# A change to a kernel

A Trainium2 kernel in raw Bass. Each change is traced through the code before it is run; then its result is given, and at the end why.

## The inputs

From the reference program:

~~~python
D_MODEL = 1024
BATCH = 1
SEQ = 256
DEPTH = 2
GRID_W = 64
CTX_LEN = 256
NORM_EPS = 1e-6
N_MOD = 6
HEAD_DIM = 64
N_Q_HEADS = 8
N_KV_HEADS = 2
GROUP = N_Q_HEADS // N_KV_HEADS
ATTN_W = N_Q_HEADS * HEAD_DIM
KV_W = N_KV_HEADS * HEAD_DIM
Q_BLOCK = 128
ROPE_THETA = 10000.0
HYENA_W = D_MODEL // 4
HYENA_SHORT = 3
HYENA_BANDS = 16
HYENA_EMB = 1 + 2 * HYENA_BANDS
HYENA_FFN = 64
HYENA_FAST_DECAY = 0.3
HYENA_SLOW_DECAY = 1.5
HYENA_TARGET = 1e-2
CONF_W = D_MODEL // 4
CONF_K = 31
N_BRANCH = 3
K_OFF = ATTN_W
HY_OFF = K_OFF + 2 * KV_W
CF_OFF = HY_OFF + 3 * HYENA_W
G_OFF = CF_OFF + 2 * CONF_W
IN_W = G_OFF + N_BRANCH * D_MODEL
N_EXPERTS = 16
N_GROUPS = 4
TOPK_GROUPS = 1
TOP_K = 2
EXPERT_FF = D_MODEL // 2
kernel_name = "hybrid_gated_attn_hyena_conformer_moe"
F32 = jnp.float32
~~~

The reference program's inputs, by name, type and shape:

~~~text
x: float32 [1, 256, 1024]
c: float32 [1, 1024]
ctx: float32 [1, 256, 1024]
c_ctx: float32 [1024]
w_mod: float32 [2, 1024, 6144]
b_mod: float32 [2, 6144]
g_norm1: float32 [2, 1024]
g_norm2: float32 [2, 1024]
w_in: float32 [2, 1024, 5120]
q_norm: float32 [2, 64]
k_norm: float32 [2, 64]
hy_short_w: float32 [2, 3, 768]
hy_short_b: float32 [2, 768]
hy_w1: float32 [2, 33, 64]
hy_b1: float32 [2, 64]
hy_w2: float32 [2, 64, 64]
hy_b2: float32 [2, 64]
hy_w3: float32 [2, 64, 512]
hy_freq: float32 [2, 64]
hy_bias: float32 [2, 256]
cf_dw_w: float32 [2, 31, 256]
cf_dw_b: float32 [2, 256]
cf_ln_g: float32 [2, 256]
cf_ln_b: float32 [2, 256]
p_attn: float32 [2, 512, 1024]
p_hyena: float32 [2, 256, 1024]
p_conv: float32 [2, 256, 1024]
w_out: float32 [2, 1024, 1024]
w_router: float32 [1024, 16]
b_router: float32 [16]
w_exp_gate: float32 [2, 16, 1024, 512]
w_exp_up: float32 [2, 16, 1024, 512]
w_exp_down: float32 [2, 16, 512, 1024]
~~~

## The kernel

This version passes the check below. Parts that the changes do not touch are left out, as marked.

~~~python
import math
from contextlib import ExitStack
import numpy as np
import concourse.bass as bass
from concourse import mybir
def shape_constants(seq, hyena_w):
    f = np.float32
    half, quarter = 32, 16
    t = np.arange(seq)
    inv = 10000.0 ** (-np.arange(0, half, 2) / half)
    row, col = (t // 64)[:, None] * inv, (t % 64)[:, None] * inv
    ang = np.concatenate([row, row, col, col], axis=-1).T
    cos, sin = np.cos(ang), np.sin(ang)
    rot = np.zeros((64, 64))
    for b in range(2):
        for i in range(quarter):
            rot[b * half + i, b * half + quarter + i] = -1.0
            rot[b * half + quarter + i, b * half + i] = 1.0
    rot2 = np.kron(np.eye(2), rot)
    theta = 2.0 * np.pi * (np.arange(seq) + 0.5) / (2 * seq)
    cc, ss = np.cos(np.outer(t, theta)), np.sin(np.outer(t, theta))
    tl = np.linspace(0.0, 1.0, seq)[:, None]
# ... lines 23 to 26 left out
    deltas = np.tile(np.linspace(lo, hi, hyena_w), 2)
# ... lines 28 to 42 left out
def hybrid_backbone(nc, A, out):
    f32, f32r, i32 = mybir.dt.float32, mybir.dt.float32r, mybir.dt.int32
    ALU, ACT, AX = mybir.AluOpType, mybir.ActivationFunctionType, mybir.AxisListType
    MUL, ADD, SUB = ALU.mult, ALU.add, ALU.subtract
    P = 128
    SEQ, D = A["x"].shape[1], A["x"].shape[2]
    DEPTH, NE, FF = A["w_mod"].shape[0], A["w_exp_gate"].shape[1], A["w_exp_gate"].shape[3]
    KT = D // P
    TOK = 2 * SEQ
    EPS = 1e-6
    UW = 256
    UE = KT * UW
    RING = 3
    BIG = 1.0e30
    NI = NE + (2 * TOK - 1) // P
    TWO_PI_HI, TWO_PI_LO, ROUND = 6.28125, 2 * math.pi - 6.28125, 1.5 * 2.0 ** 23
    PI = 3.1415925
    LAYER_SEMS = (
# ... lines 61 to 77 left out
    FIRST_GATE = len(units)
# ... lines 79 to 82 left out
    NU = len(units)
    at = {u: n for n, u in enumerate(units)}
    n_tiles = {"mod": 1, "in": 2, "gate": 2, "proj_h": 8, "proj_a": 4, "proj_c": 8, "out": 2}
# ... lines 86 to 103 left out
    def unit_view(buf, n):
        k = {"proj_h": 2, "proj_c": 2, "proj_a": 4}.get(units[n][0], KT)
        return buf[:, :].rearrange("p (k n) -> p k n", k=k)
    HEAD0 = FIRST_GATE - 1
    NH = 8
    H_SLOT = at["mod", 8]
    Q_SLOT, K_SLOT, KROT_SLOT = at["mod", 17], at["mod", 18], at["in", 4]
    U_SLOT, Y_SLOT = at["mod", 21], at["in", 7]
    ctx = ExitStack()
    with ctx:
        base = [-(-nc.sbuf_base // 64) * 64]
        LIMIT = nc.sbuf_usable_end
        def at_byte(name, shape, dt, off):
            size = 4 * int(np.prod(shape[1:]))
            assert off + size <= LIMIT, (name, off + size - LIMIT)
            return nc.alloc_sbuf_tensor_at(name, shape, dt, offset=off)
        def keep(name, shape, dt=f32):
            off = base[0]
            base[0] += -(-4 * int(np.prod(shape[1:])) // 32) * 32
            return at_byte(name, shape, dt, off)
        def region(kib):
            off = base[0]
            base[0] += int(kib * 1024)
            assert base[0] <= LIMIT, (base[0] - LIMIT)
            return off
# ... lines 129 to 132 left out
        headmean, before = keep("headmean", [P, P]), keep("before", [P, P])
        iota, rot = keep("iota", [P, P]), keep("rot", [P, P])
        headsum, fold, first = keep("headsum", [P, 2]), keep("fold", [4, 2]), keep("first", [P, 36])
# ... lines 136 to 146 left out
        CONV = region(4)
# ... lines 148 to 151 left out
        K = 1024
# ... lines 153 to 178 left out
        H = at_byte("H", [P, 2, 2, SEQ], f32, R9)
        zraw = at_byte("zraw", [P, 4, TOK], f32, R3)
        zsq = at_byte("zsq", [P, 4, TOK], f32, R3 + 8 * K)
# ... lines 182 to 194 left out
        Y = at_byte("Y", [P, 2, 2, TOK], f32, R6)
# ... lines 196 to 226 left out
        HU, EW, EP = UE // 2, 12, 6
        stage_b = at_byte("stage_b", [P, 4 * HU], f32, R3)
        stage_c = at_byte("stage_c", [P, 2 * HU], f32, R5 + 4 * K)
        def half_unit(bufs, s):
            return bufs[s // 2][:, (s % 2) * HU:(s % 2 + 1) * HU]
        def estage(j):
            if j < 6:
                return half_unit(stage, j)
            return stage_b[:, (j - 6) * HU:(j - 5) * HU] if j < 10 else stage_c[:, (j - 10) * HU:(j - 9) * HU]
# ... lines 236 to 239 left out
        bank = [ctx.enter_context(nc.psum_tensor(f"bank{i}", [P, 512], f32)) for i in range(8)]
        x_spill = nc.dram_tensor("x_spill", (P, KT * TOK), f32, kind="Internal").ap()
        y_rows = nc.dram_tensor("y_rows", ((NI + 1) * P, D), f32, kind="Internal").ap()
        def row_bank(b):
            return bank[b % 7]
        sems = {name: ctx.enter_context(nc.semaphore(name)) for name in LAYER_SEMS}
        numbers = sorted(x.num for x in sems.values())
        assert numbers == list(range(numbers[0], numbers[0] + len(numbers)))
        def sem(l, name):
            if name in LAYER_SEMS:
                return sems[name]
            if (l, name) not in sems:
                sems[l, name] = ctx.enter_context(nc.semaphore(f"{name}_{l}"))
            return sems[l, name]
        class Program:
            def __init__(self, eng, name):
                self.eng, self.steps, self.count = eng, sem("all", name), 0
            def step(self, ins):
                self.count += 1
                ins.then_inc(self.steps, 1)
            def sync(self):
                self.eng.wait_ge(self.steps, self.count)
            def then(self, ins):
                self.step(ins)
                self.sync()
        block = ctx.enter_context(nc.Block())
        def span(l):
            return TOK if l < DEPTH - 1 else SEQ
        def seqs(l):
            return span(l) // SEQ
        def small_loads(eng, l):
            def load(l, name, dst, src):
                eng.dma_start(dst, src).then_inc(sem(l, name), 16)
# ... lines 273 to 296 left out
        def _(sp):
            def load(l, name, dst, src):
                sp.dma_start(dst, src).then_inc(sem(l, name), 16)
            for name, t in (("c_ident", ident), ("c_ones", ones), ("c_headmean", headmean), ("c_before", before),
                            ("c_iota", iota), ("c_rot", rot), ("c_headsum", headsum), ("c_fold", fold),
                            ("c_first", first), ("c_cos", cosT), ("c_sin", sinT)):
                load("all", "const_in", t[:, :], A[name])
            for l in range(DEPTH):
                def unit(l, n):
                    if n >= RING:
                        sp.wait_ge(sem(l, "hi"), n - RING + 1)
                        sp.wait_ge(sem(l, "lo"), n - RING + 1)
                    sp.dma_start(unit_view(stage[n % RING], n), unit_source(l, n)).then_inc(sem("all", f"w{n % RING}"), 16)
                T = span(l)
                S = lambda name, l=l: sem(l, name)
# ... lines 312 to 336 left out
                def expert_unit(e, i, j):
                    sp.wait_ge(S("e_lo"), i * EW + j + 1)
                    if j == 8:
                        sp.sem_inc(sem("all", "passed"), 1)
                    w, r0, nr = ((A["w_exp_gate"], j % 4, 2 * P) if j < 4 else (A["w_exp_up"], j % 4, 2 * P) if j < 8
                                 else (A["w_exp_down"], j % 4, P))
                    src = w[l, bass.ds(e, 1), r0 * nr:(r0 + 1) * nr, :].rearrange("a (k p) n -> p (a k) n", p=P)
                    sp.dma_start(estage(j).rearrange("p (k n) -> p k n", k=nr // P), src).then_inc(S(f"ew{j}"), 16)
                def y_out(i):
                    sp.wait_ge(S("e_yev"), i + 1)
                    sp.dma_start(y_rows[bass.ds(i * P, P), :], yrow[:, :]).then_inc(S("y_out"), 16)
                def second_half(e, i):
                    for j in range(6, 10):
                        expert_unit(e, i, j)
                    y_out(i)
                    for j in range(10, EW):
                        expert_unit(e, i, j)
# ... lines 354 to 374 left out
        def _(pool):
            def load(l, name, dst, src):
                pool.dma_start(dst, src).then_inc(sem(l, name), 16)
            for l in range(DEPTH):
                T = span(l)
                S = lambda name, l=l: sem(l, name)
# ... lines 381 to 383 left out
                HALF = KT * TOK // 2
# ... lines 385 to 402 left out
                pool.sem_inc(sem("all", "engine_done"), 1)
        @block.scalar
        def _(act):
            a = Program(act, "act_steps")
            def fn(out_, in_, f, **kw):
                return nc.scalar.activation(out_, in_, f, **kw)
            def load(l, name, dst, src):
                act.dma_start(dst, src).then_inc(sem(l, name), 16)
            for l in range(DEPTH):
                T = span(l)
                NS = seqs(l)
                NF = 3 if NS == 2 else 2
                F0 = 0 if l == 0 else 2
                S = lambda name, l=l: sem(l, name)
                def split(n):
                    act.wait_ge(sem("all", f"w{n % RING}"), 16 * (l * len(range(n % RING, NU, RING)) + n // RING + 1))
                    if n >= RING:
                        act.wait_ge(S("zr"), first_tile[n - RING + 1])
                    fn(whi[n % RING][:, :], stage[n % RING][:, :], ACT.Copy).then_inc(S("hi"), 1)
                def tile_ready(m):
                    act.wait_ge(S("zr"), m + 1)
                def z(m):
                    return bank[m % 2]
                if l > 0:
                    act.wait_ge(sem("all", "layer_done"), l)
# ... lines 428 to 442 left out
                def squares(k0, k1):
                    for k in range(k0, k1):
                        mk = first_tile[at["out", 0]] + k
                        act.wait_ge(S(f"zf{mk % 2}"), mk // 2 + 1)
                        if k >= 2:
                            act.wait_ge(S("n2_stat"), k - 1)
                        fn(sq[:, k % 2, 0:T], xT[:, k, 0:T], ACT.Square).then_inc(S("n2_sq"), 1)
                split(0)
                split(1)
                for n, (kind, j) in enumerate(units):
# ... lines 453 to 455 left out
                    if kind == "out" and j >= 1:
                        squares(2 * j - 2, 2 * j)
                    if kind == "mod":
                        tile_ready(m)
                        if j >= 2:
                            act.wait_ge(S("modcol"), j - 1)
                        fn(modrow[:, j % 2, :], z(m)[0:4, 0:UW], ACT.Copy).then_inc(S(f"zf{m % 2}"), 1)
                    if n - F0 in (2, 4):
                        i = (n - F0) // 2 - 1
                        act.wait_ge(S("f_arg"), i + 1)
                        fn(fh[:, i, :], fh[:, i, :], ACT.Sin).then_inc(S("f_sin"), 1)
                    if n in (0, 1):
                        for k in range(4 * n, 4 * n + 4):
                            if l == 0:
                                act.wait_ge(sem("all", "xt_dve" if k % 2 else "xt_act"), k // 2 + 1)
                            fn(sq1[:, k, :], xT[:, k, :], ACT.Square).then_inc(S("n1_sq"), 1)
                    if n == F0 + 6:
                        for t in range(2):
                            act.wait_ge(S("f_raw"), t + 1)
# ... lines 475 to 486 left out
                    if kind == "in" and j < 2:
                        for t in range(2):
# ... lines 489 to 491 left out
                            act.wait_ge(S(f"zf{(m + t) % 2}"), (m + t) // 2 + 1)
                            fn(zsq[:, i, 0:T], zraw[:, i, 0:T], ACT.Square).then_inc(S("q_sq"), 1)
                    if n == 4:
                        act.wait_ge(S("mean_sq"), 1)
                        fn(rs[:, :], rs[:, :], ACT.Sqrt).then_inc(S("root"), 1)
                    if kind == "in" and j == 2:
# ... lines 498 to 503 left out
                    if n == Q_SLOT + 1:
                        act.wait_ge(S("mean_sq"), 2)
                        NQ = (T // P) * NH
                        fl = rsq[:, :, :].rearrange("p t h -> p (t h)")
                        fn(fl[:, 0:NQ], fl[:, 0:NQ], ACT.Sqrt).then_inc(S("root"), 1)
                    if n == K_SLOT:
                        act.wait_ge(S("vrows"), 1)
                        fn(vr[:, :, :].rearrange("p t n -> p (t n)"), bank[5][:, :], ACT.Copy).then_inc(S("v_ok"), 1)
                    if kind == "in" and 3 <= j < 6:
                        for t in range(2):
# ... lines 514 to 517 left out
                            if i < 4:
                                act.wait_ge(S("q_ok"), 4)
                            fn(zraw[:, i % 4, 0:T], z(m + t)[:, 0:T], ACT.Copy).then_inc(S(f"zf{(m + t) % 2}"), 1)
                    if n == K_SLOT + 1:
                        act.wait_ge(S("mean_sq"), 3)
                        fn(krs[:, :], krs[:, :], ACT.Sqrt).then_inc(S("root"), 1)
                    if n == U_SLOT:
# ... lines 525 to 578 left out
                    if n == at["gate", 9]:
                        act.wait_ge(S("mean_sq"), 4)
                        fn(crs[:, 0:T], crs[:, 0:T], ACT.Sqrt).then_inc(S("root"), 1)
                    if n == at["gate", 10]:
# ... lines 583 to 592 left out
                squares(KT - 2, KT)
                act.wait_ge(S("mean_sq"), 5)
                fn(rs[:, 0:T], rs[:, 0:T], ACT.Sqrt).then_inc(S("root"), 1)
                act.wait_ge(S("zr"), total)
                act.sem_inc(S("e_hi"), EW)
                act.sem_inc(S("y_out"), 16)
                NT = T // P
                def rows_high(b):
                    t, c = b % NT, b // NT
                    act.wait_ge(S("rows"), b + 1)
                    fn(t_hi[:, t, c * 512:(c + 1) * 512], row_bank(b)[:, :], ACT.Copy).then_inc(S("row_hi"), 1)
# ... lines 604 to 618 left out
                def esplit(i, j):
                    act.wait_ge(S(f"ew{j}"), (i + 1) * 16)
                    act.wait_ge(S("e_used"), i * EW + j + 1)
                    fn(half_unit(whi, j % EP), estage(j), ACT.Copy).then_inc(S("e_hi"), 1)
                def gathered(i):
                    act.wait_ge(S("e_used"), i * EW - 4 + EP)
                    for c in range(2):
                        act.wait_ge(S("g_hi"), i * 2 + c + 1)
                        fn(xg_hi[:, 4 * c:4 * c + 4, :].rearrange("p k n -> p (k n)"), bank[2 + c][:, :], ACT.Copy).then_inc(S("xg_hi"), 1)
                def y_evac(i):
                    act.wait_ge(S("y_out"), i * 16 + 16)
                    act.wait_ge(S("e_used"), i * EW + EP)
                    for c in range(2):
                        ins = fn(yrow[:, c * 512:(c + 1) * 512], bank[6 + c][:, :], ACT.Copy)
                    ins.then_inc(S("e_yev"), 1)
# ... lines 634 to 654 left out
                with act.Fori(0, last) as i:
                    item(i, True)
                item(last, False)
                y_evac(last + 1)
# ... lines 659 to 665 left out
        def _(dve):
            v = Program(dve, "dve_steps")
            V = nc.vector
            def tt(o, x, y, op):
                return V.tensor_tensor(o, x, y, op)
            def ts(o, x, s1, s2, op0, op1=None):
                return V.tensor_scalar(o, x, s1, s2, op0, op1) if op1 is not None else V.tensor_scalar(o, x, s1, None, op0)
            def stt(o, x, s, y, op0, op1):
                return V.scalar_tensor_tensor(out=o, in0=x, scalar=s, in1=y, op0=op0, op1=op1)
            V.memset(cst[:, :, :].bitcast(f32), 0.0).then_inc(sem("all", "cst_zero"), 1)
            V.memset(zero_rows[:, :], 0.0).then_inc(sem("all", "zeros"), 1)
            v.then(V.memset(glu[:, :, :, :], 0.0))
            dve.wait_ge(sem("all", "const_in"), 11 * 16)
            for l in range(DEPTH):
                T = span(l)
                NS = seqs(l)
                NF = 3 if NS == 2 else 2
                F0 = 0 if l == 0 else 2
                NT = T // P
                S = lambda name, l=l: sem(l, name)
                def split(n):
                    dve.wait_ge(S("hi"), n + 1)
                    if n >= RING:
                        dve.wait_ge(S("zr"), first_tile[n - RING + 1])
                    tt(wlo[n % RING][:, :], stage[n % RING][:, :], whi[n % RING][:, :].bitcast(f32), SUB).then_inc(S("lo"), 1)
                def tile_ready(m):
                    dve.wait_ge(S("zr"), m + 1)
                def z(m):
                    return bank[m % 2]
                def vcol(c):
                    return vec[:, c:c + 1]
                def modulation(half):
                    lo_, hi_ = (0, 32) if half == 0 else (32, 96)
                    dve.wait_ge(S("modcol"), 8 if half == 0 else 24)
                    b = vec[:, lo_ // 2:hi_ // 2].unsqueeze(2).to_broadcast([P, (hi_ - lo_) // 2, 2])
                    v.then(tt(modT[:, lo_:hi_].rearrange("p (c s) -> p c s", s=2), bank[7][:, lo_:hi_].rearrange("p (c s) -> p c s", s=2), b, ADD))
                    sc = (16, 64)[half]
                    g = vec[:, 48 + 8 * half:56 + 8 * half].unsqueeze(2).to_broadcast([P, KT, 2])
                    src = modT[:, sc:sc + 16].rearrange("p (k s) -> p k s", s=2)
                    v.then(ts(amp[:, half, :, :], src, 1.0, None, ADD))
                    v.then(tt(amp[:, half, :, :], amp[:, half, :, :], g, MUL))
                def shift(chunk, k, s):
                    c = chunk * 16 + 2 * k + s
                    return modT[:, c:c + 1]
                def inverse_rms(name, T_, bnk):
                    dve.wait_ge(S(f"{name}_stat"), KT)
                    ts(rs[:, 0:T_], bnk[:, 0:T_], 1.0 / D, EPS, MUL, ADD).then_inc(S("mean_sq"), 1)
                    dve.wait_ge(S("root"), 1 if name == "n1" else 5)
                    v.then(V.reciprocal(rs[:, 0:T_], rs[:, 0:T_]))
# ... lines 715 to 720 left out
                def vectors():
                    dve.wait_ge(S("vecT"), 1)
                    V.tensor_copy(vec[:, :], bank[6][:, 0:NVEC1 + NVEC2]).then_inc(S("vec_ok"), 1)
# ... lines 724 to 731 left out
                def sine_argument(i):
                    dve.wait_ge(S("f_mm"), i + 1)
                    dve.wait_ge(S("vec_ok"), 1)
                    f, n_ = fh[:, i, :], habs[0:64, 0, 0:SEQ]
                    v.then(ts(f, bank[3][0:64, 0:SEQ], vec[0:64, 96 + i:97 + i], vec[0:64, 98:99], ADD, MUL))
                    v.then(ts(n_, f, 1.0 / (2 * math.pi), ROUND, MUL, ADD))
                    v.then(ts(n_, n_, ROUND, None, SUB))
                    v.then(stt(f, n_, -TWO_PI_HI, f, MUL, ADD))
                    v.then(stt(f, n_, -TWO_PI_LO, f, MUL, ADD))
                    ts(f, f, PI, -PI, ALU.min, ALU.max).then_inc(S("f_arg"), 1)
                def taps(k0, k1):
                    for k in range(k0, min(k1, 31)):
                        for t in range(2):
                            src = glu[:, t, 0:NS, k:k + SEQ]
                            dst = conv[:, t, 0:T].rearrange("p (s n) -> p s n", s=NS)
                            w = vcol(NVEC1 + 2 * k + t)
                            if k == 0:
                                v.step(ts(dst, src, w, vcol(88 + t), MUL, ADD))
                            else:
                                dve.wait_ge(v.steps, v.count - 1)
                                v.step(stt(dst, src, w, dst, MUL, ADD))
                    v.sync()
# ... lines 754 to 756 left out
                for n, (kind, j) in enumerate(units):
# ... lines 758 to 766 left out
                    if n + 2 < NU and kind not in ("proj_h", "proj_a", "proj_c"):
                        split(n + 2)
                    if n == F0 and l > 0:
                        vectors()
                    if n - F0 in (1, 3):
                        sine_argument((n - F0) // 2)
                    if n == F0 + 5:
                        dve.wait_ge(S("fil2_in"), 32)
                        for t in range(2):
                            dve.wait_ge(S("f_mm"), 3 + t)
                            tt(hfil[:, t, :], bank[4 + t][:, :], decay[:, t, :], MUL).then_inc(S("f_raw"), 1)
                    if n == at["mod", 16]:
                        dve.wait_ge(S("f_mm"), 5)
                        v.then(V.reciprocal(hinv[:, :], bank[6][:, :]))
                        for t in range(2):
                            v.then(tt(hfil[:, t, :], hfil[:, t, :], hinv[:, :], MUL))
                        v.then(V.memset(hfil[0:1, 0, SEQ:2 * SEQ], 0.0))
                        v.step(tt(hs[:, :, :], hfil[:, :, 0:SEQ], hfil[:, :, SEQ:2 * SEQ], ADD))
                        tt(hd[:, :, :], hfil[:, :, 0:SEQ], hfil[:, :, SEQ:2 * SEQ], SUB).then_inc(S("f_sd"), 1)
                    if n == 4:
                        inverse_rms("n1", TOK, bank[2])
                    if n == at["mod", 17]:
                        dve.wait_ge(S("f_mm"), 6)
                        v.step(V.tensor_copy(H[:, 0, :, :].rearrange("p f n -> p (f n)"), bank[3][:, :]))
                        V.tensor_copy(H[:, 1, :, :].rearrange("p f n -> p (f n)"), bank[4][:, :]).then_inc(S("H_ok"), 1)
                    if 1 <= n - H_SLOT <= KT:
                        k = n - H_SLOT
                        dve.wait_ge(S("h_hi"), k)
                        tt(h_lo[:, k - 1, :], hm[:, (k - 1) % 2, :], h_hi[:, k - 1, :].bitcast(f32), SUB).then_inc(S("h_lo"), 1)
                    if kind == "in" and j < 2:
                        for t in range(2):
                            i = 2 * j + t
                            dve.wait_ge(S(f"zf{(m + t) % 2}"), (m + t) // 2 + 1)
                            if i == 0:
                                dve.wait_ge(S("h_lo"), KT)
                            ts(q[:, i, 0:T], zraw[:, i, 0:T], vcol(94), None, MUL).then_inc(S("q_g"), 1)
                    if n == Q_SLOT:
                        dve.wait_ge(S("q_stat"), 1)
                        NQ = NT * NH
                        fl = rsq[:, :, :].rearrange("p t h -> p (t h)")
                        ts(fl[:, 0:NQ], bank[6][:, 0:NQ], 1.0, 64.0 * EPS, MUL, ADD).then_inc(S("mean_sq"), 1)
                    if n == Q_SLOT + 1:
                        dve.wait_ge(S("root"), 2)
                        v.then(V.reciprocal(fl[:, 0:NQ], fl[:, 0:NQ]))
                        for i in range(4):
                            dve.wait_ge(S("q_rot"), 4)
                            dve.wait_ge(S("q_g"), i + 1)
                            v.then(tt(ropet[:, i % 2, :], bank[2 + i // 2][:, (i % 2) * SEQ:(i % 2 + 1) * SEQ], sinT[:, :], MUL))
                            v.then(tt(q[:, i, 0:SEQ], q[:, i, 0:SEQ], cosT[:, :], MUL))
                            tt(q[:, i, 0:SEQ], q[:, i, 0:SEQ], ropet[:, i % 2, :], ADD).then_inc(S("q_ok"), 1)
                    if n == K_SLOT:
                        dve.wait_ge(S("k_stat"), 1)
                        ts(krs[:, :], bank[4][:, :], EPS, None, ADD).then_inc(S("mean_sq"), 1)
                    if n == K_SLOT + 1:
                        dve.wait_ge(S("root"), 3)
                        v.then(V.reciprocal(krs[:, :], krs[:, :]))
                        v.then(tt(kraw[:, :], kraw[:, :], krs[:, :], MUL))
                        ts(kraw[:, :], kraw[:, :], vcol(95), None, MUL).then_inc(S("k_g"), 1)
                    if n == KROT_SLOT + 1:
                        dve.wait_ge(S("k_rot"), 1)
# ... lines 827 to 837 left out
                    if kind == "in" and 3 <= j < 6:
                        for t in range(2):
# ... lines 840 to 842 left out
                            dst = zhy[:, i, 0:T].rearrange("p (s n) -> p s n", s=NS)
                            v.then(ts(dst, src, vcol(64 + 6 + i), vcol(82 + i), MUL, ADD))
                            v.then(stt(dst[:, :, 1:SEQ], src[:, :, 0:SEQ - 1], vcol(64 + i), dst[:, :, 1:SEQ], MUL, ADD))
                            stt(dst[:, :, 0:SEQ - 1], src[:, :, 1:SEQ], vcol(64 + 12 + i), dst[:, :, 0:SEQ - 1], MUL, ADD).then_inc(S("short"), 1)
# ... lines 847 to 866 left out
                    if n == at["in", 7]:
# ... lines 868 to 871 left out
                        dve.wait_ge(S("glu_ok"), 2)
                    if n == at["mod", 23]:
                        for t in range(2):
                            dve.wait_ge(S("y_hy"), t + 1)
# ... lines 876 to 905 left out
                    if 0 <= i < NH:
# ... lines 907 to 915 left out
                        for c in range(NT):
                            p_ = probs[:, c, :] if c < 2 else probs[:, 2, (c - 2) * 256:(c - 1) * 256]
                            ts(p_, p_, small[:, 12 + c:13 + c], None, MUL).then_inc(S("probs"), 1)
                    if 1 <= i <= NH and i % 2 == 0:
                        dve.wait_ge(S("oa_hi"), i // 2)
# ... lines 921 to 931 left out
                    if n == at["gate", 9]:
                        dve.wait_ge(S("cf_var"), 1)
                        ts(crs[:, 0:T], bank[6][:, 0:T], 1.0 / 256, EPS, MUL, ADD).then_inc(S("mean_sq"), 1)
                        dve.wait_ge(S("root"), 4)
                        v.then(V.reciprocal(crs[:, 0:T], crs[:, 0:T]))
# ... lines 937 to 955 left out
                def esplit(i, j):
                    dve.wait_ge(S("e_hi"), i * EW + j + 1 + EW)
                    dve.wait_ge(S("e_used"), i * EW + j + 1)
                    tt(half_unit(wlo, j % EP), estage(j), half_unit(whi, j % EP).bitcast(f32), SUB).then_inc(S("e_lo"), 1)
                def rows_low(b):
                    t, c = b % NT, b // NT
                    dve.wait_ge(S("row_hi"), b + 1)
                    tt(t_lo[:, t, c * 512:(c + 1) * 512], row_bank(b)[:, :], t_hi[:, t, c * 512:(c + 1) * 512].bitcast(f32), SUB).then_inc(S("row_lo"), 1)
# ... lines 964 to 970 left out
                W = NT * NE
# ... lines 972 to 991 left out
                def pick_first(values, width, order, key, best, view):
                    v.then(V.reduce_max(best, view(values), AX.X))
                    bb = best.unsqueeze(2).to_broadcast([P, NT, width])
                    v.then(tt(view(key), view(values), bb, ALU.is_equal))
                    oo = order.unsqueeze(1).to_broadcast([P, NT, width])
                    v.then(tt(view(key), view(key), oo, MUL))
                    v.then(V.reduce_max(best, view(key), AX.X))
                    v.then(tt(view(key), view(key), bb, ALU.is_equal))
# ... lines 1000 to 1021 left out
                counts = bank[7][:, 64:64 + NE]
                v.then(ts(chunks[:, :], counts, float(P), 1.0, ALU.is_gt, ADD))
                for c in range(2, TOK // P):
                    v.then(stt(chunks[:, :], counts, float(c * P), chunks[:, :], ALU.is_gt, ADD))
# ... lines 1026 to 1035 left out
                v.then(V.tensor_copy(items_i[0:1, 0:NI], item_f[0:1, :]))
                ts(items_i[0:1, NI:NI + 1], end[0:1, NE - 1:NE], -1.0, None, ADD).then_inc(S("items_ok"), 1)
                st = starts[:, :].unsqueeze(1).to_broadcast([P, NT, NE])
                v.then(ts(e3(row(6)), st, float(P), None, MUL))
                v.then(tt(row(7), row(6), bank[7][:, 0:W], ADD))
                v.step(V.memset(posm[:, :, :], 0.0))
                v.then(ts(item_base[:, :], iota[:, 0:NI + 1], float(P), -1.0, MUL, ADD))
                ib = item_base[:, :].unsqueeze(1).to_broadcast([P, NT, NI + 1])
                rel = rt[:, 8:10, :].rearrange("p a n -> p (a n)")[:, 0:NT * (NI + 1)].rearrange("p (t i) -> p t i", t=NT)
                for c in range(2):
# ... lines 1046 to 1049 left out
                    v.then(stt(posm[:, 0:NT, :], rel, 0.0, posm[:, 0:NT, :], ALU.max, ADD))
                    v.then(ts(rowid[:, c:c + 2 * NT - 1:2], tokv[:, 4 + c, 0:NT], float(P), None, ADD))
                v.then(ts(posm[:, :, :], posm[:, :, :], -1.0, None, ADD))
                def picks(i, col):
                    dve.wait_ge(S("g_lo"), i * 2 + 2)
                    for t in range(NT):
                        ins = ts(pick[:, t, :], iota[:, :], posm[:, t, col], None, ALU.is_equal)
                    ins.then_inc(S("pick"), 1)
                def gathered(i, c):
                    dve.wait_ge(S("g_lo"), i * 2 + c + 3)
                    dve.wait_ge(S("e_used"), i * EW - 4 + EP)
                    V.tensor_copy(xg_lo[:, 4 * c:4 * c + 4, :].rearrange("p k n -> p (k n)"), bank[4 + c][:, :]).then_inc(S("xg_lo"), 1)
# ... lines 1062 to 1086 left out
                with dve.Fori(0, last) as i:
                    item(i, True)
                item(last, False)
                dve.wait_ge(S("y_out"), (last + 3) * 16)
                dve.sem_inc(S("rows_ok"), 1)
                for t in range(NT + 1):
                    if t < NT:
                        dve.wait_ge(S(f"yg{t // 2}"), 4 * 16)
                        if t >= 2:
                            dve.wait_ge(S("combT"), t - 1)
                        v.then(ts(comb[:, t % 2, :], yg[:, t, 0, :], tokv[:, 1, t:t + 1], None, MUL))
                        stt(comb[:, t % 2, :], yg[:, t, 1, :], tokv[:, 2, t:t + 1], comb[:, t % 2, :], MUL, ADD).then_inc(S("combined"), 1)
                    if t >= 1:
# ... lines 1100 to 1114 left out
                            V.tensor_copy(orow[:, t, c * 512:(c + 1) * 512], bank[2 * t + c][:, :]).then_inc(sem("all", "orow_ok"), 1)
                    dve.sem_inc(sem("all", "layer_done"), 1)
        @block.tensor
        def _(pe):
            MM = nc.tensor.matmul
            def T_(o, i, n=P):
                return nc.tensor.transpose(o, i, ident[0:n, 0:n])
            pe.wait_ge(sem("all", "const_in"), 11 * 16)
            for l in range(DEPTH):
                T = span(l)
                NS = seqs(l)
                NF = 3 if NS == 2 else 2
                F0 = 0 if l == 0 else 2
                NT = T // P
                S = lambda name, l=l: sem(l, name)
                if l > 0:
                    pe.wait_ge(sem("all", "layer_done"), l)
                    pe.sem_inc(sem("all", "passed"), 1)
                def vectors():
                    pe.wait_ge(S("vec_in"), 16 * 16)
                    T_(bank[6][:, 0:NVEC1], vrow1[0:NVEC1, :], NVEC1)
                    T_(bank[6][:, NVEC1:NVEC1 + NVEC2], vrow2[0:NVEC2, :], NVEC2).then_inc(S("vecT"), 1)
                if l == 0:
                    vectors()
                    pe.wait_ge(sem("all", "c_silu"), 1)
# ... lines 1140 to 1151 left out
                def unit_ready(n):
                    pe.wait_ge(S("lo"), n + 1)
                def tile_free(m):
                    if m >= 2:
                        pe.wait_ge(S(f"zf{m % 2}"), m // 2)
                def three(o, w, x_, start, stop):
                    MM(o, w[0], x_[0], start=start, stop=False)
                    MM(o, w[0], x_[1], start=False, stop=False)
                    return MM(o, w[1], x_[0], start=False, stop=stop)
                def mod_columns(jj):
                    mm = first_tile[at["mod", jj]]
                    pe.wait_ge(S(f"zf{mm % 2}"), mm // 2 + 1)
                    if jj == 8:
                        pe.wait_ge(S("mod_done"), 1)
                    for c in range(2):
                        col = (2 * jj + c) * 2
                        ins = MM(bank[7][:, col:col + 2], modrow[:, jj % 2, c * P:(c + 1) * P], fold[:, :], start=True, stop=True)
                    ins.then_inc(S("modcol"), 1)
                def square_sums(k0, k1):
                    for k in range(k0, k1):
                        pe.wait_ge(S("n2_sq"), k + 1)
                        MM(bank[2][:, 0:T], ones[:, :], sq[:, k % 2, 0:T], start=(k == 0), stop=(k == KT - 1)).then_inc(S("n2_stat"), 1)
                mods = 0
                for n, (kind, j) in enumerate(units):
                    m = first_tile[n]
                    unit_ready(n)
                    hi, lo = unit_view(whi[n % RING], n), unit_view(wlo[n % RING], n)
                    if kind == "mod":
                        tile_free(m)
                        if n == 0 and l == 0:
# ... lines 1182 to 1186 left out
                    if kind in ("in", "gate", "out"):
                        if kind == "in" and j == 2:
                            N = TOK
                        else:
                            N = T
# ... lines 1192 to 1202 left out
                    if kind in ("proj_h", "proj_a", "proj_c"):
# ... lines 1204 to 1206 left out
                        for t in range(n_tiles[kind]):
# ... lines 1208 to 1211 left out
                            ins.then_inc(S("zr"), 1)
                    if n == F0 and l > 0:
                        vectors()
                    if kind == "out" and j >= 1:
                        square_sums(2 * j - 2, 2 * j)
                    upto = sum(1 for u in units[:n + 1] if u[0] == "mod")
                    if not (kind == "mod" and j not in (7, 23)):
                        target = upto
                    else:
                        target = upto - 1
                    while mods < target:
                        mod_columns(mods)
                        mods += 1
                    if n == F0:
                        pe.wait_ge(S("fil_in"), 16 * 5)
                        MM(bank[3][0:64, 0:SEQ], fw1[:, :], feat[:, :], start=True, stop=True).then_inc(S("f_mm"), 1)
                    if n in (1, 2):
                        for k in range(4 * n - 4, 4 * n):
                            pe.wait_ge(S("n1_sq"), k + 1)
                            MM(bank[2][:, :], ones[:, :], sq1[:, k, :], start=(k == 0), stop=(k == KT - 1)).then_inc(S("n1_stat"), 1)
                    if n == F0 + 2:
                        pe.wait_ge(S("f_sin"), 1)
                        MM(bank[3][0:64, 0:SEQ], fw2[:, :], fh[:, 0, :], start=True, stop=True).then_inc(S("f_mm"), 1)
                    if n == F0 + 4:
                        pe.wait_ge(S("f_sin"), 2)
                        for t in range(2):
                            MM(bank[4 + t][:, :], fh[:, 1, t * P:(t + 1) * P], fw3[:, :], start=True, stop=True).then_inc(S("f_mm"), 1)
                    if n == F0 + 6:
                        pe.wait_ge(S("f_abs"), 2)
                        for t in range(2):
                            ins = MM(bank[6][:, :], ones[:, :], habs[:, t, :], start=(t == 0), stop=(t == 1))
                        ins.then_inc(S("f_mm"), 1)
                    if n == at["in", 1]:
                        pe.wait_ge(S("f_sd"), 1)
                        for f in range(2):
                            o = bank[3][:, f * SEQ:(f + 1) * SEQ]
                            for t in range(2):
                                MM(o, fwd0[:, 0, t, f * P:(f + 1) * P], hs[:, t, :], start=(t == 0), stop=False)
                            MM(o, ones[0:1, :], hrow_d[:, :], start=False, stop=True)
                        for f in range(2):
                            o = bank[4][:, f * SEQ:(f + 1) * SEQ]
                            for t in range(2):
                                ins = MM(o, fwd0[:, 1, t, f * P:(f + 1) * P], hd[:, t, :], start=(t == 0), stop=(t == 1))
                        ins.then_inc(S("f_mm"), 1)
                    if n == Q_SLOT:
                        pe.wait_ge(S("q_sq"), 4)
                        for i in range(4):
                            for t in range(NT):
                                c = t * NH + 2 * i
                                ins = MM(bank[6][:, c:c + 2], zsq[:, i, t * P:(t + 1) * P], headsum[:, :], start=True, stop=True)
                        ins.then_inc(S("q_stat"), 1)
                        pe.wait_ge(S("H_ok"), 1)
                        for i in range(4):
                            pe.wait_ge(S("q_g"), i + 1)
                            MM(bank[2 + i // 2][:, (i % 2) * SEQ:(i % 2 + 1) * SEQ], rot[:, :], q[:, i, 0:SEQ], start=True, stop=True).then_inc(S("q_rot"), 1)
                    if n == K_SLOT:
                        pe.wait_ge(S("k_sq"), 1)
                        pe.wait_ge(S("H_ok"), 1)
                        MM(bank[4][:, :], headmean[:, :], ksq[:, :], start=True, stop=True).then_inc(S("k_stat"), 1)
                        mv = first_tile[at["in", 2]] + 1
                        pe.wait_ge(S(f"zf{mv % 2}"), mv // 2 + 1)
                        for t in range(4):
                            ins = T_(bank[5][:, t * P:(t + 1) * P], vT[:, t * P:(t + 1) * P])
                        ins.then_inc(S("vrows"), 1)
                    if n == KROT_SLOT:
                        pe.wait_ge(S("k_g"), 1)
                        MM(bank[4][:, 0:SEQ], rot[:, :], kraw[:, 0:SEQ], start=True, stop=True).then_inc(S("k_rot"), 1)
                    if n == U_SLOT:
                        pe.wait_ge(S("v_ok"), 1)
                        pe.wait_ge(S("q_ok"), 4)
                        pe.wait_ge(S("u"), 2)
                        for b in range(2):
                            for s in range(NS):
                                for c in range(2):
                                    o = s * SEQ + c * P
                                    ins = T_(bank[5 + b][:, o:o + P], zhy[:, 2 + c, s * SEQ + b * P:s * SEQ + (b + 1) * P])
                            ins.then_inc(S("uT"), 1)
                    if n == at["in", 6]:
                        pe.wait_ge(S("tab_in"), 32)
# ... lines 1291 to 1319 left out
                    if 0 <= i < NH:
                        if i == 0:
                            pe.wait_ge(S("k_ok"), 1)
                            pe.wait_ge(S("q_ok"), 4)
                        else:
                            pe.wait_ge(S("exp"), NT * i)
                        b0 = 64 * (i % 2)
                        kk = kd[b0:b0 + 64, i // 4, :]
                        for c in range(NT):
                            qq = q[b0:b0 + 64, i // 2, c * P:(c + 1) * P]
                            if c < 2:
                                ins = MM(bank[2 + c][:, :], qq, kk, start=True, stop=True)
                            else:
                                ins = MM(bank[4][:, (c - 2) * 256:(c - 1) * 256], qq, kk[:, SEQ:TOK], start=True, stop=True)
                        ins.then_inc(S("score"), 1)
                    if 1 <= i <= NH:
# ... lines 1336 to 1404 left out
                def gather(i, q0, q1):
                    for q_ in range(q0, q1):
                        part, kk = q_ // KT, q_ % KT
                        c, k = kk // 4, kk % 4
                        src, b0, name = (t_hi, 2, "g_hi") if part == 0 else (t_lo, 4, "g_lo")
                        if q_ == 0:
                            pe.wait_ge(S("pick"), i + 1)
                        for t in range(NT):
                            ins = MM(bank[b0 + c][:, k * P:(k + 1) * P], src[:, t, kk * P:(kk + 1) * P], pick[:, t, :], start=(t == 0), stop=(t == NT - 1))
                        if k == 3:
                            ins.then_inc(S(name), 1)
                GSTEPS = (0, 1, 2, 3, 5, 6, 7, 9, 12) if NT == 4 else (0, 0, 1, 2, 3, 4, 5, 6, 9)
# ... lines 1417 to 1472 left out
_INS = ["x", "c", "ctx", "c_ctx", "w_mod", "b_mod", "g_norm1", "g_norm2", "w_in", "q_norm", "k_norm",
# ... lines 1474 to 1476 left out
def kernel(**inputs):
# ... lines 1478 to 1488 left out
    for name, a in arrays.items():
        aps[name[3:]] = nc.dram_tensor(name, a.shape, _mybir.dt.from_np(a.dtype), kind="ExternalInput").ap()
    out = nc.dram_tensor("out_0", inputs["x"].shape, _mybir.dt.float32, kind="ExternalOutput").ap()
# ... lines 1492 to 1495 left out
~~~

## The check

Each version is built for the chip and then run in the instruction-level simulator with its race detector on. The run must end, and the outputs must be finite and agree with the reference within bounds. A version can fail by a data race, a semaphore race, a deadlock, NaN or inf, wrong values, a read of memory that it has not written, or a refusal by the build. The simulator fills memory that was never written with NaN and refuses most reads of bytes that still belong to an earlier tile.

## Change 1, to the kernel above

~~~diff
--- before.py
+++ after.py
@@ -412,7 +412,7 @@
                 T = span(l)
                 NS = seqs(l)
                 NF = 3 if NS == 2 else 2
-                F0 = 0 if l == 0 else 2
+                F0 = 0 if l == 0 else 4
                 S = lambda name, l=l: sem(l, name)
                 def split(n):
                     act.wait_ge(sem("all", f"w{n % RING}"), 16 * (l * len(range(n % RING, NU, RING)) + n // RING + 1))
@@ -680,7 +680,7 @@
                 T = span(l)
                 NS = seqs(l)
                 NF = 3 if NS == 2 else 2
-                F0 = 0 if l == 0 else 2
+                F0 = 0 if l == 0 else 4
                 NT = T // P
                 S = lambda name, l=l: sem(l, name)
                 def split(n):
@@ -785,7 +785,7 @@
                         tt(hd[:, :, :], hfil[:, :, 0:SEQ], hfil[:, :, SEQ:2 * SEQ], SUB).then_inc(S("f_sd"), 1)
                     if n == 4:
                         inverse_rms("n1", TOK, bank[2])
-                    if n == at["mod", 17]:
+                    if n == at["mod", 19]:
                         dve.wait_ge(S("f_mm"), 6)
                         v.step(V.tensor_copy(H[:, 0, :, :].rearrange("p f n -> p (f n)"), bank[3][:, :]))
                         V.tensor_copy(H[:, 1, :, :].rearrange("p f n -> p (f n)"), bank[4][:, :]).then_inc(S("H_ok"), 1)
@@ -1124,7 +1124,7 @@
                 T = span(l)
                 NS = seqs(l)
                 NF = 3 if NS == 2 else 2
-                F0 = 0 if l == 0 else 2
+                F0 = 0 if l == 0 else 4
                 NT = T // P
                 S = lambda name, l=l: sem(l, name)
                 if l > 0:
@@ -1241,7 +1241,9 @@
                         for t in range(2):
                             ins = MM(bank[6][:, :], ones[:, :], habs[:, t, :], start=(t == 0), stop=(t == 1))
                         ins.then_inc(S("f_mm"), 1)
-                    if n == at["in", 1]:
+                    if n == at["in", 3]:
+                        pe.wait_ge(S("q_ok"), 4)
+                        pe.wait_ge(S("mean_sq"), 3)
                         pe.wait_ge(S("f_sd"), 1)
                         for f in range(2):
                             o = bank[3][:, f * SEQ:(f + 1) * SEQ]
@@ -1260,13 +1262,11 @@
                                 c = t * NH + 2 * i
                                 ins = MM(bank[6][:, c:c + 2], zsq[:, i, t * P:(t + 1) * P], headsum[:, :], start=True, stop=True)
                         ins.then_inc(S("q_stat"), 1)
-                        pe.wait_ge(S("H_ok"), 1)
                         for i in range(4):
                             pe.wait_ge(S("q_g"), i + 1)
                             MM(bank[2 + i // 2][:, (i % 2) * SEQ:(i % 2 + 1) * SEQ], rot[:, :], q[:, i, 0:SEQ], start=True, stop=True).then_inc(S("q_rot"), 1)
                     if n == K_SLOT:
                         pe.wait_ge(S("k_sq"), 1)
-                        pe.wait_ge(S("H_ok"), 1)
                         MM(bank[4][:, :], headmean[:, :], ksq[:, :], start=True, stop=True).then_inc(S("k_stat"), 1)
                         mv = first_tile[at["in", 2]] + 1
                         pe.wait_ge(S(f"zf{mv % 2}"), mv // 2 + 1)
@@ -1275,6 +1275,7 @@
                         ins.then_inc(S("vrows"), 1)
                     if n == KROT_SLOT:
                         pe.wait_ge(S("k_g"), 1)
+                        pe.wait_ge(S("H_ok"), 1)
                         MM(bank[4][:, 0:SEQ], rot[:, :], kraw[:, 0:SEQ], start=True, stop=True).then_inc(S("k_rot"), 1)
                     if n == U_SLOT:
                         pe.wait_ge(S("v_ok"), 1)
~~~

### Trace

1. The diff, in order.
 - ACT: `F0` for layer 1 goes from 2 to 4. It moves the Sin calls and the `f_raw` block.
 - DVE: the same `F0`. It moves `vectors()`, `sine_argument`, and the `hfil` product.
 - DVE: the copies of banks 3 and 4 into `H`, with `H_ok`, move from `mod 17` to `mod 19`.
 - PE: the same `F0`. It moves `vectors()` and the filter matmuls in banks 3 to 6.
 - PE: the spectrum matmuls (`hs`, `hd` into banks 3 and 4) and the `f_sd` wait move from `in 1` to `in 3`, with new waits on `q_ok` 4 and `mean_sq` 3.
 - PE: the `H_ok` waits at `Q_SLOT` and `K_SLOT` go.
 - PE: an `H_ok` wait is added at `KROT_SLOT`.

2. Unit numbering. The list is left out. Printed facts: `h_lo` is produced for `1 <= n - H_SLOT <= KT`, and the first `in` waits for `h_lo` 8. The Q block needs both `in 0` and `in 1` before `mod 17`, and K needs `in 2` before `mod 18`. With `mod 0..15` first and then `in j, mod 16+j` in alternation, the numbers are `in 0`=16, `mod 16`=17, `in 1`=18, `mod 17`=19, `in 2`=20, `mod 18`=21, `in 3`=22, `mod 19`=23, `in 4`=24. `FIRST_GATE` would be 32. This is an inference; another order that fits is `mod 16`=16, `in 0`=17, with the rest unchanged.

3. Does `F0`=4 deadlock in layer 1? At n=4, DVE runs `vectors()`, waiting on `vecT`, before `inverse_rms`. PE issues the two transposes at n=4 after its mod tile; that tile needs `lo` 5 and an ACT evacuation of an earlier tile. Neither needs `mean_sq`, on which ACT stops only after its own n=4 evacuation. The chain continues: `f_mm` 1 at PE 4, `f_arg` 1 at DVE 5, Sin at ACT 6, PE 6, DVE 7, ACT 8, PE 8, DVE 9, ACT and PE 10. Each wait points to an equal or earlier slot. No cycle is visible.

4. Is `vec` filled before its readers in layer 1? `sine_argument` at n=5 waits `vec_ok` 1. `modulation(0)` waits `modcol` 8, which cannot arrive before about slot 7, so the DVE queue reaches it after n=5, past that wait. Closed. Whether `habs`, `hfil` or `fh`, whose moved writes now run up to slot 10, share bytes with `hm` or `h_hi` lies in left-out layout lines.

5. Moved spectrum matmuls and banks 3 and 4. Bank 3 holds rotated q from `Q_SLOT`; DVE reads it until `q_ok` 4, and PE at n=22 waits for that. Bank 4 holds `k_stat`; DVE reads it in the operation that makes `mean_sq` 3, and PE waits for that. Both increments sit on the reading instructions, so they signal completion. Afterwards `H_ok` guards the DVE copies, and PE waits for it at n=24 before `k_rot` overwrites bank 4. Score matmuls in bank 3 come later still.

6. Do the new waits close a cycle? `q_ok` 4 comes from DVE 20 and needs `root` 2 from ACT 20 and `q_rot` 4 from PE 19. `mean_sq` 3 comes from DVE 21 and needs `k_stat` from PE 21. DVE `split(23)` at 21 needs `hi` 24 and, of PE, only tiles before unit 21. At n=23 DVE waits `f_mm` 6 from PE 22. At n=24 PE waits `H_ok` from DVE 23. No cycle.

7. What did the removed waits also cover? `f_sd` at `in 1` preceded everything at `Q_SLOT`. The event comes from DVE at `mod 16`:
`v.then(V.reciprocal(hinv[:, :], bank[6][:, :]))`, then the products, then `f_sd`. At `Q_SLOT` PE writes `MM(bank[6][:, c:c + 2], zsq..., start=True, stop=True)`. In the old text the `f_sd` wait at n=18 placed this write after the reciprocal, and `H_ok` did so again only after `q_stat`. Now `f_sd` is first awaited at n=22. Question: does another edge order the read of bank 6 before the write?

8. Candidate edges for step 7.
 - `unit_ready(19)` waits `lo` 20. That comes from `split(19)`, issued in DVE iteration 17 by `split(n + 2)`, which stands above the reciprocal in that same iteration. It does not cover it.
 - `q_sq` 4 comes from ACT squares. They follow `zf`, and `zf` follows `zr`; neither passes through DVE after iteration 16.
 - `tile_free` waits on ACT evacuations only, and `modcol` is made by PE.
 - `q_g` is awaited after the bank 6 matmuls, so it comes too late; `q_g` 3 would have covered the read.
 - `split(20)`, after the reciprocal in DVE order, is first awaited at PE n=20.
 No printed edge remains. DVE may still be reading bank 6 while PE writes it.

9. Severity. `hinv` takes all 512 columns of bank 6, and the q sums land in its first 32 columns for NT=4, over all 128 partitions. The Trainium skill's PSUM page says that a TensorE write and a VectorE read of one bank and quadrant at once raise a collision, and that order must come from semaphores. If the unlisted order were `mod 16`=16, `in 0`=17, then `split(19)` would be issued in iteration 17, after the synced reciprocal, and `lo` 20 would close this. The verdict leans on the alternation of step 2.

10. Remaining places. `hs` and `hd` now live until n=22 and `H` is written at 23; whether `zhy` or a reloaded `fwd0` overlaps them is in left-out lines. Bank 5 at `K_SLOT` was read for `hfil` before `f_raw`, which ACT awaits for `f_abs`, which PE awaits at `F0 + 6`, so that stays ordered.

11. Weighing. Deadlock and values look sound, and the new bank guards are right. The strongest finding is the lost transitive order of the DVE read and the PE write of bank 6 at `Q_SLOT`, present in both layers. With the likely unit order the race detector should report it. The hidden unit order and region layout leave some chance of a pass.

Verdict before the run: it fails with a data race (chance of passing: 30 in 100).

### Result

The version failed with a data race.

~~~text
PsumBankConflict: PSUM bank conflict (core 0): PE WRITE(bank6) and the earlier DVE READ(bank6) both use PSUM bank 6, partitions 0-31, and nothing orders them: the earlier instruction is DVE instruction #69 and engine PE is only synchronized with DVE instructions through #68.
Prior Instruction I-2816 : DVE Reciprocal wait:S[f_mm]>=5 out=[dt.float32@hinv_106_set:[[512, 128], [1, 512]]] in=[dt.float32@bank6_set:[[512, 128], [1, 512]]]  update:S[dve_steps_all]++1
Current Instruction I-5748 :  PE Matmult wait:S[q_sq]>=4 out=[dt.float32@bank6_set:[[512, 128], [1, 2]]] in=[dt.float32@headsum_64_set:[[2, 128], [1, 2]], dt.float32@zsq_111_set:[[2048, 128], [1, 128]]] start_tensor_calc=True stop_tensor_calc=True tile_size=(128, 128) tile_position=(0, 0) 
~~~

## Trying a fix

Steps 7 and 8 found it: I-2816, DVE instruction #69, is the `hinv` reciprocal of bank 6; I-5748 is the first `q_stat` matmul, behind `q_sq` 4. PE is synchronized only through #68. `Q_SLOT` needs `f_sd` 1 before that write.

~~~diff
--- before.py
+++ after.py
@@ -1257,4 +1257,5 @@
                         ins.then_inc(S("f_mm"), 1)
                     if n == Q_SLOT:
+                        pe.wait_ge(S("f_sd"), 1)
                         pe.wait_ge(S("q_sq"), 4)
                         for i in range(4):
~~~

`f_sd` rises after the synchronized reciprocal in the `mod 16` iteration, so PE cannot write bank 6 early in either layer. That iteration needs only `f_mm` 5, which PE gave long before `Q_SLOT`, so no cycle appears. Banks 2 to 5 keep their guards. The remaining risk is hidden: `hs`, `hd`, the forward table or `H` may share bytes with `zhy` or reloaded tables in left-out layout lines, now that their lifetimes run later. Chance of passing: 62 in 100.

The patched version passed the check.

The run confirms that `f_sd` at `Q_SLOT` closes the conflict with no fault behind it in the simulator; the patched version was not run on a chip. The patch cures the race and makes the later `f_sd` wait redundant. It gives up some deferral: PE's q sums now also wait for `hs` and `hd`. "That iteration needs only `f_mm` 5" is false: `split(n + 2)` there also waits `hi` and `zr`. The byte-sharing risk was a guess at left-out lines.

## Why change 1 failed

In the passing kernel PE had already waited `f_sd` 1 at `in 1`, and DVE raises `f_sd` after the reciprocal and its `v.then` sync. That wait ordered the bank 6 read in passing, ahead of everything at `Q_SLOT`. The rule that decides the case is that two engines on one bank and partition quadrant need a semaphore between them; it comes from the message and from the Trainium skill's PSUM page.

A chip could be harmed: the skill page gives a collision error and wrong read data when the two accesses overlap, and late DVE work would read q sums into `hinv`. Whether they overlap in time was not run.

The trace in hindsight. The verdict before the run was right. Steps 7 and 8 decided it and hold: they name the reciprocal, the q-sum matmul and the lost `f_sd` edge.

Step 5 is false where it says that both increments sit on the reading instructions. `mean_sq` 3 does, but `q_ok` sits on the later add into `q`. The read of bank 3 is the `ropet` product, and the `v.then` sync after it orders the increment, so the guard still holds.

Step 2's unit numbers are a guess from printed constraints, and steps 3 and 5 to 10 lean on them. The message settles step 9's doubt whether `lo` 20 covers the read: it does not. The patched version leaves the moved spectrum matmuls and the `F0` shift as they are, so its pass agrees with steps 3 and 6, which found no cycle, and the reused bytes left open in steps 4 and 10 led to no failure in the simulator.

To carry over. When a semaphore wait is moved later on an engine's queue, list each PSUM bank and each SBUF range that the engine touches between the wait's old and new place. Check that another wait still covers every conflicting earlier access by another engine, including accesses that the moved wait ordered only in passing.
